# A change to a kernel

A Trainium2 kernel in raw Bass. Each change is traced through the code before it is run; then its result is given, and at the end why.

## The inputs

From the reference program:

~~~python
D_MODEL = 1024
BATCH = 1
SEQ = 256
DEPTH = 2
CTX_LEN = 256
GRID_W = 64
N_HEADS = 8
QK_NOPE = 64
QK_ROPE = 32
QK_DIM = QK_NOPE + QK_ROPE
V_DIM = 64
Q_LORA = 384
KV_LORA = 256
ROPE_BASE = 10000.0
Q_BLOCK = 128
ATTN_W = N_HEADS * V_DIM
ATTN_SCALE = QK_DIM ** -0.5
POOL_WINDOWS = (2, 4, 8, 16)
POOL_GROUPS = 4
POOL_GC = 128
POOL_W = POOL_GROUPS * POOL_GC
FFT_GROUPS = 4
FFT_GC = 128
FFT_W = FFT_GROUPS * FFT_GC
N_BRANCH = 3
OFF_Q = 0
OFF_KV = OFF_Q + Q_LORA
OFF_KR = OFF_KV + KV_LORA
OFF_POOL = OFF_KR + QK_ROPE
OFF_FFT = OFF_POOL + POOL_W
OFF_GATE = OFF_FFT + FFT_W
IN_COLS = OFF_GATE + N_BRANCH * D_MODEL
D_FF = 2816
N_EXPERTS = 8
TOP_K = 2
D_FF_EXPERT = 2816
N_DENSE = (DEPTH + 1) // 2
N_MOE = DEPTH // 2
EPS = 1e-6
kernel_name = "hybrid_mla_pool_fourier_moe_dit"
_drawn_inputs = setup_inputs
def setup_inputs(seed: int = 0) -> dict:
    key = jax.random.key(seed)
    ks = iter(jax.random.split(key, 40))
    D = D_MODEL
    def nrm(shape, scale):
        return jax.random.normal(next(ks), shape, jnp.float32) * scale
    def gain(shape):
        return 1.0 + nrm(shape, 0.02)
    return {
        'x': nrm((BATCH, SEQ, D), 1.0),
        'c': nrm((BATCH, D), 1.0),
        'ctx': nrm((BATCH, CTX_LEN, D), 1.0),
        'c_ctx': nrm((D,), 1.0),
        'w_mod': nrm((DEPTH, D, 6 * D), 0.5 * D ** -0.5),
        'b_mod': nrm((DEPTH, 6 * D), 0.02),
        'g_norm1': gain((DEPTH, D)),
        'w_in': nrm((DEPTH, D, IN_COLS), D ** -0.5),
        'b_gate': nrm((DEPTH, N_BRANCH * D), 0.02),
        'g_q': gain((DEPTH, Q_LORA)),
        'w_uq': nrm((DEPTH, Q_LORA, N_HEADS, QK_DIM), Q_LORA ** -0.5),
        'g_kv': gain((DEPTH, KV_LORA)),
        'w_ukv': nrm((DEPTH, KV_LORA, N_HEADS, QK_NOPE + V_DIM), KV_LORA ** -0.5),
        'w_pool': nrm((DEPTH, POOL_GROUPS, POOL_GC, POOL_GC), POOL_GC ** -0.5),
        's_pool': 1.0 + nrm((DEPTH, POOL_W), 0.1),
        'w_oa': nrm((DEPTH, ATTN_W, D), ATTN_W ** -0.5),
        'w_ob': nrm((DEPTH, POOL_W, D), POOL_W ** -0.5),
        'w_oc': nrm((DEPTH, FFT_W, D), FFT_W ** -0.5),
        'w_out': nrm((DEPTH, D, D), D ** -0.5),
        'g_norm2': gain((DEPTH, D)),
        'ffn_w1': nrm((N_DENSE, D, D_FF), D ** -0.5),
        'ffn_w3': nrm((N_DENSE, D, D_FF), D ** -0.5),
        'ffn_w2': nrm((N_DENSE, D_FF, D), D_FF ** -0.5),
        'moe_router': nrm((N_MOE, D, N_EXPERTS), D ** -0.5),
        'moe_bias': nrm((N_MOE, N_EXPERTS), 0.01),
        'moe_w1': nrm((N_MOE, N_EXPERTS, D, D_FF_EXPERT), D ** -0.5),
        'moe_w3': nrm((N_MOE, N_EXPERTS, D, D_FF_EXPERT), D ** -0.5),
        'moe_w2': nrm((N_MOE, N_EXPERTS, D_FF_EXPERT, D), D_FF_EXPERT ** -0.5),
        'g_final': gain((D,)),
    }
def setup_inputs(seed=0):
    import zlib
    import numpy as np
    out = dict(_drawn_inputs(seed))
    spreads = {}
    factors = {'ctx': 3.38,
     'g_norm1': 5.706,
     'b_gate': 8.0,
     'g_q': 8.0,
     'g_kv': 8.0,
     'g_norm2': 3.626,
     'moe_bias': 3.604,
     'g_final': 2.732}
    for name, (base, spread) in spreads.items():
        noise = np.random.default_rng([zlib.crc32(name.encode()), seed]).standard_normal(out[name].shape)
        drawn = base * np.exp(spread * noise) if base else spread * noise
        out[name] = __import__('jax').numpy.asarray(drawn.astype(out[name].dtype))
    for name, factor in factors.items():
        out[name] = (out[name] * factor).astype(out[name].dtype)
    return out
~~~

## The kernel

This version passes the check below. Parts that the changes do not touch are left out, as marked.

~~~python
import concourse.bass as bass
from concourse import mybir
from concourse.alu_op_type import AluOpType as ALU
ACT = mybir.ActivationFunctionType
F32 = mybir.dt.float32
F32R = mybir.dt.float32r
I32 = mybir.dt.int32
U32 = mybir.dt.uint32
AX = mybir.AxisListType.X
P = 128
D = 1024
KD = D // P
SEQ = 256
# ... lines 14 to 23 left out
KKV = KV_LORA // P
SCALE = float(QK) ** -0.5
GROUPS = 4
PAD = 8
# ... lines 28 to 33 left out
EXPERTS = 8
# ... lines 35 to 39 left out
SPLIT = 3
DIRECT = 3
DENSE_STAGE = 3
DENSE_SPLIT = 2
# ... lines 44 to 52 left out
CHUNKS = FF // CW
# ... lines 54 to 56 left out
SLOTS = 128
LINE = 512
MOE_UNITS = EXPERTS * UNITS
assert UNITS % STAGE == 0 and UNITS % SPLIT == 0 and EXPERTS % PAIR == 0
SCATTER_AT = (1, 2)
GATHER_AT = (4, 6)
def split_stream():
    tiles = []
    for layer in range(DEPTH):
# ... lines 66 to 68 left out
        if layer == 0:
            for half, ks in enumerate(DOWN):
# ... lines 71 to 74 left out
class Walk:
    def __init__(self):
        self.first, self.step, at, ends = {}, {}, 0, set()
        for key, n in split_stream():
            pair = [p for p in TOGETHER if key in p]
            step = 2 if pair else 1
            start = at - n + 1 if pair and key == pair[0][1] else at
            self.first[key], self.step[key] = start, step
            at += n
            last = start + step * (n - 1)
            ends.add(last)
# ... lines 86 to 91 left out
        self.number = {b: n + 1 for n, b in enumerate(self.marks)}
    def block(self, key, k):
        return self.first[key] + self.step[key] * k
# ... lines 95 to 100 left out
EARLY_MODS = KD
# ... lines 102 to 110 left out
def mod_plan():
    plan = {("start", 0): START_UNITS // 2, ("start", 1): START_UNITS // 2}
    plan |= {("in", 0, j): n for j, n in enumerate((1, 1, 1, 1, 1, 1, 0, 0, 0, 0, 1, 0, 1, 0))}
# ... lines 114 to 141 left out
    "gate": KD * BRANCHES, "o_full": KD * BRANCHES, "o_used": KD * BRANCHES, "y_add": 2 * KD,
    "y_hi": KD, "y_lo": KD, "x_mix": KD,
}
_CHUNKS = EXPERTS * CHUNKS
# ... lines 146 to 152 stand in the diff
def expert_steps(x):
    for c in range(CHUNKS):
        cc = x * CHUNKS + c
        for n, kind in enumerate(STEPS):
            if cc == 0 and kind == "w":
                continue
            yield (3 * cc - 1 + n if cc else n), cc, c, kind
def load_order(walk, direct_at):
    out, seen = [], set()
    def add(item):
        if item not in seen:
            seen.add(item)
            out.append(item)
    def tile(*key):
        for u in range(walk.first[key] // SPLIT_BLOCKS, walk.first[key + ("end",)] // SPLIT_BLOCKS + 1):
            add(("s", u))
    for layer in range(DEPTH):
# ... lines 170 to 173 left out
        for key in [("pool", layer), ("v", layer), ("head", layer, 0)]:
            add(("d", direct_at[key]))
        for m in range(KD * BRANCHES):
            tile("gate", layer, m)
            if m % 4 == 2 and m < 2 * (HEADS - 1):
                add(("d", direct_at[("head", layer, m // 4 + 1)]))
            add(("d", direct_at[("proj", layer, m // 2)]))
        for j in range(KD):
            tile("out", layer, j)
        if layer == 0:
            for half, ks in enumerate(DOWN):
# ... lines 185 to 191 left out
def build(nc, A):
    walk = Walk()
    direct = direct_stream()
    direct_at = {key: n for n, key in enumerate(direct)}
# ... lines 196 to 215 left out
    ones = fixed.take("ones", [P, P])
    ident = fixed.take("ident", [P, P])
    iota = fixed.take("iota", [P, P])
    before = fixed.take("before", [P, P])
# ... lines 220 to 231 left out
    router = fixed.take("router", [P, KD, EXPERTS])
    r_bias = fixed.take("r_bias", [P, EXPERTS])
# ... lines 234 to 323 left out
    htok = Region(max(ex.at, nr.at))
    htok_hi = htok.take("htok_hi", [P, 2, D], F32R)
    htok_lo = htok.take("htok_lo", [P, 2, D], F32R)
    rt_logit = htok.take("rt_logit", [P, 2, EXPERTS])
    rt_top = htok.take("rt_top", [P, 2, 8])
    rt_index = htok.take("rt_index", [P, 2, 8], U32)
    rt_indexf = htok.take("rt_indexf", [P, 2, 8])
    rt_one = htok.take("rt_one", [P, 2, 2, EXPERTS])
    rt_w = htok.take("rt_w", [P, 2, 5])
    comb = htok.take("comb", [P, 2, 2 * EXPERTS])
    mask = htok.take("mask", [P, 2, EXPERTS])
    posm = htok.take("posm", [P, 2, 2, 2 * EXPERTS])
    most = htok.take("most", [P, 1])
    most_i = htok.take("most_i", [P, 1], I32)
    sel = htok.take("sel", [P, 2, SLOTS], F32R)
    selT = htok.take("selT", [P, 2, SEQ], F32R)
    xg_hi = htok.take("xg_hi", [P, 2, KD, SLOTS], F32R)
    xg_lo = htok.take("xg_lo", [P, 2, KD, SLOTS], F32R)
    w_slot = htok.take("w_slot", [P, 2])
    xrow = htok.take("xrow", [P, D])
# ... lines 344 to 352 left out
    ps = [nc.alloc_psum_tensor(f"ps{b}", [P, 512], F32) for b in range(8)]
    def hslot(k, n):
        slots = KD * SEQ // n
        return hf[:, :, :].rearrange("p k t -> p (k t)")[:, (k % slots) * n:(k % slots) * n + n]
    sems = {}
    def S(name):
        if name not in sems:
            sems[name] = nc.alloc_semaphore(name)
        return sems[name]
# ... lines 362 to 393 left out
    def passed(name, p):
        return FIRST_PASS[name] * p
# ... lines 396 to 399 left out
    def nth(tag):
        return [t for t, _ in norms].index(tag)
# ... lines 402 to 413 left out
    def _(sp):
# ... lines 415 to 472 left out
        sp.wait_ge(S("most_ready"), 1)
# ... lines 474 to 481 left out
    def _(act):
# ... lines 483 to 508 left out
        def root(tag, first):
            n = T - first
            act.wait_ge(S("norm_var"), nth(tag) + 1)
            act.activation(std[:, 0:n // P], var[:, 0:n // P], ACT.Sqrt).then_inc(S("norm_std"), 1)
        def norm(tag, first):
# ... lines 514 to 526 left out
            def hi(k):
                act.wait_ge(S("norm_hf"), 2 * KD * nth(tag) + len(parts) * (k + 1))
                act.activation(h_hi[:, k, first:T], hslot(k, n), ACT.Copy).then_inc(S("norm_hhi"), 1)
            act.wait_ge(S("norm_coef"), 2 * nth(tag) + 2)
            for k in range(KD):
                act.wait_ge(S("norm_nt"), KD * nth(tag) + k + 1)
                if k >= slots:
                    act.wait_ge(S("norm_hlo"), KD * nth(tag) + k - slots + 1)
# ... lines 535 to 547 left out
        for layer in range(DEPTH):
            lc = c0(layer)
            if layer == 0:
# ... lines 551 to 553 left out
                for g in range(EARLY_GROUPS):
                    act.wait_ge(S("mod_rows"), g + 1)
                    act.activation(m_rows[:, g * GC:(g + 1) * GC], ps[2 + g][0:2, :], ACT.Copy).then_inc(S("m_rows"), 1)
# ... lines 557 to 559 left out
            for j, name in enumerate(TILES):
# ... lines 561 to 565 left out
                src = ps[j % 2][:, 0:T - a]
                if name.startswith("kv"):
                    dst = pkv[:, int(name[2]), a:T]
                elif name.startswith("q"):
                    dst = pq[:, int(name[1]), a:T]
                elif name.startswith("fft"):
                    dst = pf[:, int(name[3]), a:T]
                else:
                    if name == "pool0":
                        act.wait_ge(S("pads"), earlier("pads", layer) + 1)
                    dst = pool_in[:, int(name[4]), a // SEQ:2, PAD:PAD + SEQ]
                    src = src.rearrange("p (s t) -> p s t", t=SEQ)
                act.activation(dst, src, ACT.Copy).then_inc(S("in_evac"), 1)
                if name == "q2":
                    for i in range(KKV + KQ):
# ... lines 581 to 585 left out
                        rows = pkv[:, i, :] if i < KKV else pq[:, i - KKV, s0:T]
                        act.activation(lsq[:, i % 2, s0:T], rows, ACT.Square).then_inc(S("lsq"), 1)
# ... lines 588 to 592 left out
            for n in range(GROUPS * len(streams(layer))):
# ... lines 594 to 596 left out
                act.activation(fg[:, n % 2, :], ps[2 + n % 2][:, :], ACT.Copy).then_inc(S("fg"), 1)
# ... lines 598 to 601 left out
            def query_rows(h):
                act.wait_ge(S("qk_full"), qk_full(layer, "q", h))
                at = head_at(h)[0]
                act.activation(qT[at:at + NOPE, h % 2, lc:T], ps[7][at:at + NOPE, 0:T - lc], ACT.Copy).then_inc(S("qk_rows"), 1)
            def key_rows(h):
# ... lines 607 to 610 left out
                act.activation(kT[at:at + NOPE, h % 2, :], ps[7][at:at + NOPE, :], ACT.Copy).then_inc(S("qk_rows"), 1)
            for t in range(T // P):
# ... lines 613 to 615 left out
                act.activation(v_rows(t), ps[2 + t % 2][:, :], ACT.Copy).then_inc(S("v_sb"), 1)
            todo = items(layer)
            per = len(todo) // HEADS
            def exps(n):
# ... lines 620 to 623 left out
                act.activation(prob[:, n % 2, 0:keys], ps[2 + n % 2][:, 0:keys], ACT.Exp, scale=SCALE,
                               bias=stat[:, 1, n % 4:n % 4 + 1], accum_out=stat[:, 2, n % 4:n % 4 + 1])\
                    .then_inc(S("prob"), 1)
            def probs_t(n):
# ... lines 628 to 631 left out
                act.activation(pT[:, n % 2, 0:keys], ps[4 + n % 2][:, 0:keys], ACT.Copy).then_inc(S("pT"), 1)
# ... lines 633 to 660 left out
            def merged_hi(j):
                act.wait_ge(S("y_add"), earlier("y_add", layer) + KD + j + 1)
                act.activation(ym_hi[:, j, lc:T], yacc[:, j, lc:T], ACT.Copy, scale=0.5).then_inc(S("y_hi"), 1)
# ... lines 664 to 674 left out
            if layer == 0:
                def hidden_hi(i):
# ... lines 677 to 679 left out
                    act.activation(u_hi[:, i % USLOTS, :], fu[:, i % 2, :], ACT.Copy).then_inc(S("u_hi"), 1)
                for half, ks in enumerate(DOWN):
                    for i in ks:
                        split_hi(walk.units_up_to("upu", i) + 1)
                        act.wait_ge(S("walked"), walk.tile("upg", i))
                        if i == 0:
                            act.wait_ge(S("norm_hlo"), KD * nth("n2_0") + KD)
# ... lines 687 to 691 left out
                    for j in range(KD):
                        split_hi(walk.units_up_to("down", half, j) + 1)
                        if half == 1:
                            square("n1_1", 0, j)
# ... lines 696 to 705 stand in the diff
                act.wait_ge(S(f"e_in{w % STAGE}"), passed("e_in", p) + v0 * 16 + 16 * (w // STAGE + 1))
                act.wait_ge(used, passed("e_used", p) + v0 * STAGE + (w + 1))
                act.activation(ehi[:, w % SPLIT, :], estage[:, w % STAGE, :], ACT.Copy).then_inc(S("e_hi_done"), 1)
            def gathered_rows(e, x):
# ... lines 710 to 715 stand in the diff
                    act.activation(xg_hi[:, x % 2, 4 * f:4 * f + 4, :], ps[5 + f][:, :].rearrange("p (k s) -> p k s", s=SLOTS), ACT.Copy)\
                        .then_inc(S("xg_hi"), 1)
            def turned_select(e, x):
                act.wait_ge(S("st_full"), passed("st_full", p) + e + (x + 1))
                act.activation(selT[:, x % 2, :], ps[7][:, 0:SEQ], ACT.Copy).then_inc(S("selT"), 1)
                act.activation(w_slot[:, x % 2:x % 2 + 1], ps[7][:, SEQ:SEQ + 1], ACT.Copy).then_inc(S("w_slot"), 1)
            def hidden_hi(c_, pc):
                act.wait_ge(S("tr_full"), passed("tr_full", p) + c_ + (pc + 1))
                act.activation(ehT_hi[:, pc % 2, :, :], ps[2][:, pc % 2 * 256:pc % 2 * 256 + 256].rearrange("p (b s) -> p b s", s=SLOTS), ACT.Copy)\
                    .then_inc(S("ehT_hi"), 1)
            def rows_hi(e, x, v0, w):
                act.wait_ge(used, passed("e_used", p) + v0 * STAGE + (SPLIT + w + 1))
# ... lines 728 to 731 left out
                for f in range(2):
                    act.activation(y_rows[:, 2 * f:2 * f + 2, 0:SEQ], ps[3 + f][:, :].rearrange("p (a c) -> p a c", a=2), ACT.Copy,
                                   scale=w_slot[:, (x - 1) % 2:(x - 1) % 2 + 1]).then_inc(S("y_hi_e"), 1)
            def expert(e, v0, c_, x):
                for w, cc, c, kind in expert_steps(x):
                    if kind == "ga":
                        if x + 1 < EXPERTS and c == GATHER_AT[0] + 1:
                            gathered_rows(e, x + 1)
                        if x + 1 < EXPERTS and c == GATHER_AT[1] + 1:
                            gathered_hi(e, x + 1)
                            turned_select(e, x + 1)
# ... lines 743 to 748 stand in the diff
                        rows_hi(e, x, v0, w)
# ... lines 750 to 761 stand in the diff
            expert(0, 0, 0, 0)
            with act.Fori(0, EXPERTS // PAIR - 1) as e2:
                for x in (1, 2):
                    expert(e2 * PAIR, e2 * (PAIR * UNITS // STAGE), e2 * (PAIR * CHUNKS), x)
            expert(0, 0, 0, EXPERTS - 1)
            act.activation(warm[:, p:p + 1], ones[:, 0:1], ACT.Sqrt)
# ... lines 768 to 770 left out
            act.wait_ge(used, passed("e_used", p) + SPLIT + MOE_UNITS)
        def last_rows_hi(tag):
            slot = w_slot[:, (EXPERTS - 1) % 2:(EXPERTS - 1) % 2 + 1]
            for f in range(2):
                act.activation(y_rows[:, 2 * f:2 * f + 2, 0:SEQ], ps[3 + f][:, :].rearrange("p (a c) -> p a c", a=2), ACT.Copy, scale=slot)\
# ... lines 776 to 778 left out
        with act.If(most_r[0] > SLOTS):
# ... lines 780 to 786 left out
    def _(dve):
        split_at = [0]
        def split_lo(upto):
            while split_at[0] < min(upto, walk.units):
                u = split_at[0]
                dve.wait_ge(S("hi_done"), u + 1)
                dve.tensor_tensor(wlo[:, u % DENSE_SPLIT, :, :], stage[:, u % DENSE_STAGE, :].rearrange("p (b c) -> p b c", c=P),
                                  whi[:, u % DENSE_SPLIT, :, :], ALU.subtract).then_inc(S("lo_done"), 1)
                split_at[0] += 1
        def inverse_root(tag, first):
            n = T - first
            dve.wait_ge(S("norm_ss"), summed(tag))
            dve.tensor_scalar(var[:, 0:n // P], bank(tag)[:, 0:n // P], 1.0 / D, EPS, ALU.mult, ALU.add).then_inc(S("norm_var"), 1)
            dve.wait_ge(S("norm_std"), 1 * nth(tag) + 1)
            dve.reciprocal(rstd[:, 0:n // P], std[:, 0:n // P]).then_inc(S("norm_rstd"), 1)
            dve.wait_ge(S("norm_rstd"), 1 * nth(tag) + 1)
            for t in range(n // P):
                ins = dve.tensor_scalar(diag[:, t, :], ident[:, :], rstd[:, t:t + 1], None, ALU.mult)
            ins.then_inc(S("norm_diag"), 1)
        def add_square(tag, first, k):
            n = T - first
            dve.wait_ge(S("norm_sq"), KD * nth(tag) + k + 1)
# ... lines 809 to 811 left out
            dve.tensor_tensor(sq[:, 0, 0:n], sq[:, 0, 0:n], sq[:, square_slot(tag, k), 0:n], ALU.add).then_inc(S("norm_add"), 1)
        def norm(tag, first):
# ... lines 814 to 816 left out
            dve.wait_ge(S("norm_all"), nth(tag) + 1)
            if tag == "fin":
                for g in range(2):
                    dve.tensor_tensor(nt[:, g, :].rearrange("p (a t) -> p a t", a=2), xT[:, 4 * g:4 * g + 2, SEQ:T],
                                      bank(tag)[:, 0:SEQ].unsqueeze(1).to_broadcast([P, 2, SEQ]), ALU.mult).then_inc(S("fin_nt"), 1)
# ... lines 822 to 825 left out
            def lo(k):
                dve.wait_ge(S("norm_hhi"), KD * nth(tag) + k + 1)
                dve.tensor_tensor(h_lo[:, k, first:T], hslot(k, n), h_hi[:, k, first:T], ALU.subtract)\
                    .then_inc(S("norm_hlo"), 1)
            parts = 2 if first == 0 else 1
            for k in range(KD):
                if k >= 2:
                    dve.wait_ge(S("norm_hf"), 2 * KD * nth(tag) + parts * (k - 1))
                dve.tensor_tensor(nt[:, k % 2, 0:n], xT[:, k, first:T], ps[6][:, 0:n], ALU.mult).then_inc(S("norm_nt"), 1)
                if k >= 2:
                    lo(k - 2)
            lo(KD - 2)
            lo(KD - 1)
        def coefs(layer, i):
            for s in (0, 1):
# ... lines 841 to 844 left out
                dve.scalar_tensor_tensor(coef[:, 2 * layer + i, s, :], mod[:, layer, s, at:at + KD], 1.0,
                                         gains[:, 2 * layer + i, :], ALU.add, ALU.mult)\
                    .then_inc(S("norm_coef"), 1)
        def turned_mods():
            rows = ps[7][:, 0:2 * EARLY_MODS].rearrange("p (j s) -> p j s", s=2)
            for s in (0, 1):
                dve.tensor_tensor(mod[:, 0, s, 0:EARLY_MODS], rows[:, :, s], b_mod[:, 0, 0:EARLY_MODS], ALU.add).then_inc(S("mods"), 1)
        def mods(layer, first, last):
            dve.wait_ge(S("mod_unit"), unit[0])
            for s in (0, 1):
                upto = min(last, 2 * KD) if layer == 1 and s == 0 else last
                dve.tensor_tensor(mod[:, layer, s, first:upto], mod[:, layer, s, first:upto], b_mod[:, layer, first:upto],
                                  ALU.add).then_inc(S("mods"), 1)
        unit = [0]
        def cond_rows(times):
            dve.wait_ge(S("crow_t"), times)
            dve.scalar_tensor_tensor(crow[:, :, :], crow[:, :, :], 1.0, gw[:, :, :], ALU.add, ALU.mult).then_inc(S("crow"), 1)
            dve.wait_ge(S("crow"), times)
        def mod_units(*key):
            for _ in range(mod_plan().get(key, 0)):
                u = unit[0]
                if u < START_UNITS:
                    if u % (START_UNITS // 2) == 0:
                        dve.wait_ge(S(f"start_in{u // (START_UNITS // 2)}"), 16 * START_UNITS // 2)
                    rows = mw_b[:, u, :]
                else:
                    at = u - START_UNITS
                    dve.wait_ge(S(f"mod_in{at % 2}"), 16 * (at // 2 + 1))
                    rows = gw[:, at % 2, :]
# ... lines 874 to 876 left out
                for s in mod_streams(layer, j):
                    dst = rows if s == 1 else junk[key[0]][:, :]
                    ins = dve.scalar_tensor_tensor(dst, rows, 0.5, crow[:, s, :], ALU.mult, ALU.mult,
# ... lines 880 to 900 left out
        for layer in range(DEPTH):
            lc = c0(layer)
            norm(f"n1_{layer}", 0)
            for j, name in enumerate(TILES):
# ... lines 905 to 921 left out
                if name == "fft2":
# ... lines 923 to 927 left out
                    for i in range(KKV + KQ):
                        s0 = 0 if i < KKV else lc
                        rows = pkv[:, i, :] if i < KKV else pq[:, i - KKV, s0:T]
# ... lines 931 to 960 left out
            def row_max(n):
                _, _, keys = todo[n]
                dve.wait_ge(S("s_full"), earlier("s_full", layer) + n + 1)
                dve.tensor_reduce(stat[:, 0, n % 4:n % 4 + 1], ps[2 + n % 2][:, 0:keys], AX, ALU.max).then_inc(S("max"), 1)
# ... lines 965 to 1022 left out
            def merged_lo(j):
                dve.wait_ge(S("y_hi"), earlier("y_hi", layer) + j + 1)
                dve.scalar_tensor_tensor(ym_lo[:, j, lc:T], yacc[:, j, lc:T], 0.5, ym_hi[:, j, lc:T], ALU.mult, ALU.subtract)\
# ... lines 1026 to 1032 left out
            for j in range(KD):
# ... lines 1034 to 1037 left out
                for s in streams(layer):
                    at = s * SEQ
                    ins = dve.scalar_tensor_tensor(xT[:, j, at:at + SEQ], ps[4 + j % 2][:, at - lc:at - lc + SEQ],
                                                   mod[:, layer, s, 2 * KD + j:2 * KD + j + 1],
                                                   xT[:, j, at:at + SEQ], ALU.mult, ALU.add)
# ... lines 1043 to 1052 left out
            if layer == 0:
                for half, ks in enumerate(DOWN):
                    for i in ks:
# ... lines 1056 to 1063 left out
                        dve.tensor_tensor(u_lo[:, i % USLOTS, :], fu[:, i % 2, :], u_hi[:, i % USLOTS, :], ALU.subtract)\
# ... lines 1065 to 1068 left out
                    for j in range(KD):
# ... lines 1070 to 1075 left out
                        for s in (0, 1):
                            at = s * SEQ
                            ins = dve.scalar_tensor_tensor(xT[:, j, at:at + SEQ], ps[4 + j % 2][:, at:at + SEQ],
                                                           mod[:, 0, s, 5 * KD + j:5 * KD + j + 1],
                                                           xT[:, j, at:at + SEQ], ALU.mult, ALU.add)
# ... lines 1081 to 1085 left out
                coefs(1, 1)
        chain = [0]
        def step(ins):
            chain[0] += 1
# ... lines 1090 to 1112 stand in the diff
            for t in range(2):
                step(dve.tensor_scalar(rt_w[:, t, 2:3], rt_w[:, t, 1:2], 1.0, None, ALU.add))
                step(dve.reciprocal(rt_w[:, t, 3:4], rt_w[:, t, 2:3]))
                step(dve.tensor_tensor(rt_w[:, t, 4:5], rt_w[:, t, 1:2], rt_w[:, t, 3:4], ALU.mult))
                step(dve.tensor_scalar(comb[:, t, 0:EXPERTS], rt_one[:, t, 0, :], rt_w[:, t, 3:4], None, ALU.mult))
                step(dve.scalar_tensor_tensor(comb[:, t, 0:EXPERTS], rt_one[:, t, 1, :], rt_w[:, t, 4:5], comb[:, t, 0:EXPERTS], ALU.mult, ALU.add))
        def experts(p):
            def lo(v0, w):
                dve.wait_ge(S("e_hi_done"), passed("e_hi_done", p) + v0 * STAGE + (w + 1))
                dve.tensor_tensor(elo[:, w % SPLIT, :], estage[:, w % STAGE, :], ehi[:, w % SPLIT, :], ALU.subtract)\
                    .then_inc(S("e_lo_done"), 1)
            def select(e, x):
                if x or p:
# ... lines 1126 to 1131 stand in the diff
                    dve.tensor_tensor(xg_lo[:, x % 2, 4 * f:4 * f + 4, :], ps[5 + f][:, :].rearrange("p (k s) -> p k s", s=SLOTS),
                                      xg_hi[:, x % 2, 4 * f:4 * f + 4, :], ALU.subtract).then_inc(S("xg_lo"), 1)
            def hidden_lo(c_, pc):
                dve.wait_ge(S("ehT_hi"), passed("ehT_hi", p) + c_ + (pc + 1))
                dve.tensor_tensor(ehT_lo[:, pc % 2, :, :], ps[2][:, pc % 2 * 256:pc % 2 * 256 + 256].rearrange("p (b s) -> p b s", s=SLOTS),
                                  ehT_hi[:, pc % 2, :, :], ALU.subtract).then_inc(S("ehT_lo"), 1)
            def rows_lo(e, x):
                slot = w_slot[:, (x - 1) % 2:(x - 1) % 2 + 1]
                dve.wait_ge(S("w_slot"), passed("w_slot", p) + e + x)
                for f in range(2):
                    dve.wait_ge(S("y_hi_e"), passed("y_hi_e", p) + e * 2 + (2 * x + f - 1))
                    dve.scalar_tensor_tensor(y_rows[:, 4 + 2 * f:6 + 2 * f, 0:SEQ], ps[3 + f][:, :].rearrange("p (a c) -> p a c", a=2), slot,
                                             y_rows[:, 2 * f:2 * f + 2, 0:SEQ], ALU.mult, ALU.subtract).then_inc(S("y_lo_e"), 1)
            def add_rows(e, x, k4):
                dve.wait_ge(S("sc_full"), passed("sc_full", p) + e * 4 + (4 * x + k4 + 1))
                for i in range(2):
                    kk = 2 * k4 + i
                    dve.scalar_tensor_tensor(xT[:, kk, SEQ:T], ps[5 + k4 % 2][:, i * SEQ:(i + 1) * SEQ],
                                             mod[:, 1, 1, 5 * KD + kk:5 * KD + kk + 1], xT[:, kk, SEQ:T],
                                             ALU.mult, ALU.add).then_inc(S("x_add"), 1)
            def expert(e, v0, c_, x):
                for w, cc, c, kind in expert_steps(x):
                    if kind == "ga":
# ... lines 1155 to 1157 left out
                        if x + 1 < EXPERTS and c == GATHER_AT[1] + 1:
                            gathered_lo(e, x + 1)
                        if cc >= 1:
                            hidden_lo(c_, cc - 1)
                    if kind == "gb":
                        dve.wait_ge(S("et"), passed("et", p) + c_ + (cc + 1))
                        dve.tensor_tensor(eu[:, cc % 2, :], et[:, cc % 2, :], ps[cc % 2][:, CW:2 * CW], ALU.mult).then_inc(S("eu"), 1)
                    if kind == "w" and c == 0:
                        rows_lo(e, x)
                    if kind == "w" and x + 1 < EXPERTS and c == SCATTER_AT[1] + 1:
                        select(e, x + 1)
                    if w + SPLIT < MOE_UNITS:
# ... lines 1170 to 1181 stand in the diff
            expert(0, 0, 0, 0)
            with dve.Fori(0, EXPERTS // PAIR - 1) as e2:
                for x in (1, 2):
                    expert(e2 * PAIR, e2 * (PAIR * UNITS // STAGE), e2 * (PAIR * CHUNKS), x)
# ... lines 1186 to 1188 left out
        def last_rows_lo(tag):
            slot = w_slot[:, (EXPERTS - 1) % 2:(EXPERTS - 1) % 2 + 1]
            for f in range(2):
                dve.wait_ge(S(f"{tag}_hi"), f + 1)
                dve.scalar_tensor_tensor(y_rows[:, 4 + 2 * f:6 + 2 * f, 0:SEQ], ps[3 + f][:, :].rearrange("p (a c) -> p a c", a=2), slot,
                                         y_rows[:, 2 * f:2 * f + 2, 0:SEQ], ALU.mult, ALU.subtract).then_inc(S(f"{tag}_lo"), 1)
        def last_adds(tag):
            for k4 in range(KD // 2):
                dve.wait_ge(S(f"{tag}_sc"), k4 + 1)
                for i in range(2):
                    kk = 2 * k4 + i
                    dve.scalar_tensor_tensor(xT[:, kk, SEQ:T], ps[5 + k4 % 2][:, i * SEQ:(i + 1) * SEQ],
                                             mod[:, 1, 1, 5 * KD + kk:5 * KD + kk + 1], xT[:, kk, SEQ:T],
                                             ALU.mult, ALU.add).then_inc(S(f"{tag}_add"), 1)
        most_r = []
        experts(0)
        with dve.If(most_r[0] > SLOTS):
# ... lines 1206 to 1212 left out
    def _(pool):
# ... lines 1214 to 1219 left out
        for layer in range(DEPTH):
# ... lines 1221 to 1226 left out
            pool.wait_ge(S("norm_hlo"), KD * nth(f"n1_{layer}") + KD)
            pool.memset(pool_in[:, :, :, :], 0.0).then_inc(S("pads"), 1)
            n = [0]
            def step(ins):
                n[0] += 1
                ins.then_inc(S("win"), 1)
                pool.wait_ge(S("win"), earlier("win", layer) + n[0])
# ... lines 1234 to 1236 left out
            for g in range(GROUPS):
                pool.wait_ge(S("in_evac"), earlier("in_evac", layer) + 5 + GROUPS + g + 1)
                rows = pool_in[:, g, s0:2, :]
                src = rows
                for a in range(g + 1):
                    reach = 1 << a
                    start = (2 << a) - 1
                    dst = win[:, a % 2, s0:2, :]
                    step(pool.tensor_tensor(dst[:, :, start:PW], src[:, :, start:PW], src[:, :, start - reach:PW - reach], ALU.add))
                    src = dst
                at = PAD + (1 << g) - 1
                dst = win[:, (g + 1) % 2, s0:2, 0:SEQ]
                for s in range(s0, 2):
                    step(pool.tensor_tensor(win[:, (g + 1) % 2, s, 0:SEQ], win[:, g % 2, s, at:at + SEQ], inv_n[:, g, :], ALU.mult))
                if g == 0:
                    pool.wait_ge(S("lnorm"), earlier("lnorm", layer) + KKV + KQ)
                pool.tensor_tensor(mixed[:, 0, g, lc:T].rearrange("p (s t) -> p s t", t=SEQ), dst, rows[:, :, PAD:PAD + SEQ], ALU.subtract)\
# ... lines 1254 to 1261 left out
    def _(pe):
        at = [0]
        def block_passes(out, key, k, rhs_hi, rhs_lo, first, last):
# ... lines 1265 to 1269 left out
            hi, lo = whi[:, u % DENSE_SPLIT, i, :], wlo[:, u % DENSE_SPLIT, i, :]
            pe.matmul(out, hi, rhs_hi, start=first, stop=False)
# ... lines 1272 to 1302 left out
        def added_squares(tag, first):
            pe.wait_ge(S("norm_add"), added(tag, KD - 2))
            sum_squares(tag, first, 0, True, False)
            pe.wait_ge(S("norm_sq"), KD * nth(tag) + KD)
            sum_squares(tag, first, KD - 1, False, True).then_inc(S("norm_ss"), 1)
        def everywhere(tag, first):
            pe.wait_ge(S("norm_diag"), nth(tag) + 1)
# ... lines 1310 to 1319 left out
        for layer in range(DEPTH):
            lc = c0(layer)
            for j, name in enumerate(TILES):
# ... lines 1323 to 1328 left out
                for k in range(KD):
                    if j == 0:
                        pe.wait_ge(S("norm_hlo"), KD * nth(f"n1_{layer}") + k + 1)
# ... lines 1332 to 1412 left out
            def scores(n):
                h, q, keys = todo_a[n]
                rows = head_at(h)[2]
# ... lines 1416 to 1501 left out
            if layer == 0:
                for half, ks in enumerate(DOWN):
                    for i in ks:
# ... lines 1505 to 1511 left out
                        for w, k in order:
                            if i == 0:
                                pe.wait_ge(S("norm_hlo"), KD * nth("n2_0") + k + 1)
                            block_passes(ps[2 * w + i % 2][:, :], (("upg", "upu")[w], i), k, h_hi[:, k, :], h_lo[:, k, :], k == 0, k == KD - 1)
                    for j in range(KD):
# ... lines 1517 to 1520 left out
                        for n, i in enumerate(ks):
                            if j == 0:
                                pe.wait_ge(S("u_lo"), i + 1)
                            block_passes(ps[4 + j % 2][:, :], ("down", half, j), n, u_hi[:, i % USLOTS, :], u_lo[:, i % USLOTS, :], n == 0, n == len(ks) - 1)
                added_squares("n1_1", 0)
                everywhere("n1_1", 0)
# ... lines 1527 to 1563 stand in the diff
                        if f == 0:
                            pe.wait_ge(S("sel"), passed("sel", p) + e * 2 + 2 * (x + 1))
                        if x >= 2:
                            pe.wait_ge(S("x_add"), passed("x_add", p) + e * KD + KD * (x - 1))
                        for t in range(2):
                            for n, rows in enumerate((htok_hi, htok_lo)):
                                ins = pe.matmul(ps[5 + f][:, :], sel[:, t, :], rows[:, t, f * 512:f * 512 + 512],
# ... lines 1571 to 1582 stand in the diff
                    pe.wait_ge(S("selT"), passed("selT", p) + e + x)
                    pe.wait_ge(S("w_slot"), passed("w_slot", p) + e + x)
                for t in range(2):
                    pe.transpose(ps[7][:, t * P:(t + 1) * P], sel[:, t, :].bitcast(F32), ident[:, :])
                for t in range(2):
                    ins = pe.matmul(ps[7][:, SEQ:SEQ + 1], sel[:, t, :].bitcast(F32), one_of(comb[:, t, :], e, x), start=(t == 0), stop=(t == 1))
                ins.then_inc(S("st_full"), 1)
            def turn(c_, pc):
                pe.wait_ge(S("eu"), passed("eu", p) + c_ + (pc + 1))
                for i in range(2):
                    ins = pe.transpose(ps[2][:, pc % 2 * 256 + i * P:pc % 2 * 256 + (i + 1) * P], eu[:, pc % 2, i * P:(i + 1) * P], ident[:, :])
                ins.then_inc(S("tr_full"), 1)
            def split_unit(v0, w):
                pe.wait_ge(S("e_lo_done"), passed("e_lo_done", p) + v0 + (STAGE + w + 1))
                return ehi[:, w % SPLIT, :], elo[:, w % SPLIT, :]
            def up(cc, x, v0, w, second):
                hi, lo = split_unit(v0, w)
                for i in range(4):
                    kk = i + 4 * second
                    o = ps[cc % 2][:, :]
                    cols = slice(i * 512, i * 512 + 512)
                    pe.matmul(o, xg_hi[:, x % 2, kk, :], hi[:, cols], start=(kk == 0), stop=False)
                    pe.matmul(o, xg_hi[:, x % 2, kk, :], lo[:, cols], start=False, stop=False)
                    ins = pe.matmul(o, xg_lo[:, x % 2, kk, :], hi[:, cols], start=False, stop=(kk == KD - 1))
                ins.then_inc(used, 1)
            def down(c_, pc, c, v0, w):
                hi, lo = split_unit(v0, w)
                pe.wait_ge(S("ehT_lo"), passed("ehT_lo", p) + c_ + (pc + 1))
                for i in range(2):
                    a_hi, a_lo = ehT_hi[:, pc % 2, i, :], ehT_lo[:, pc % 2, i, :]
                    first, last = c == 0 and i == 0, c == CHUNKS - 1 and i == 1
                    for f in range(2):
                        cols = slice(i * D + f * 512, i * D + f * 512 + 512)
                        pe.matmul(ps[3 + f][:, :], a_hi, hi[:, cols], start=first, stop=False)
                        pe.matmul(ps[3 + f][:, :], a_hi, lo[:, cols], start=False, stop=False)
                    for f in range(2):
                        cols = slice(i * D + f * 512, i * D + f * 512 + 512)
                        ins = pe.matmul(ps[3 + f][:, :], a_lo, hi[:, cols], start=False, stop=last)
                ins.then_inc(used, 1)
            def scatter(e, x, fills):
# ... lines 1623 to 1625 left out
                for k4 in fills:
                    if k4 < 2:
                        pe.wait_ge(S("xg_lo"), passed("xg_lo", p) + e * 2 + (2 * x + k4 + 1))
# ... lines 1629 to 1634 left out
                        pe.matmul(o, y_rows[:, kk // 2, at:at + P], selT[:, (x - 1) % 2, :], start=True, stop=False)
                        ins = pe.matmul(o, y_rows[:, 4 + kk // 2, at:at + P], selT[:, (x - 1) % 2, :], start=False, stop=True)
                    ins.then_inc(S("sc_full"), 1)
            def expert(e, v0, c_, x):
# ... lines 1639 to 1650 stand in the diff
                    else:
                        if c == 1:
                            if x >= 1:
                                pe.wait_ge(S("y_lo_e"), passed("y_lo_e", p) + e * 2 + 2 * x)
                            elif p == 1:
                                pe.wait_ge(S("fx_lo"), 2)
                        down(c_, cc - 1, (c - 1) % CHUNKS, v0, w)
                        if x >= 1 and c in SCATTER_AT:
# ... lines 1659 to 1666 stand in the diff
            with pe.Fori(0, EXPERTS // PAIR - 1) as e2:
                for x in (1, 2):
                    expert(e2 * PAIR, e2 * (PAIR * UNITS), e2 * (PAIR * CHUNKS), x)
            expert(0, 0, 0, EXPERTS - 1)
            turn(0, EXPERTS * CHUNKS - 1)
# ... lines 1672 to 1688 left out
        def last_squares(k):
            pe.wait_ge(S("norm_sq"), KD * nth("fin") + k + 1)
# ... lines 1691 to 1695 left out
        with pe.If(most_r[0] > SLOTS):
# ... lines 1697 to 1706 left out
def _constants():
# ... lines 1708 to 1728 left out
    for g, w in enumerate((2, 4, 8, 16)):
# ... lines 1730 to 1732 left out
    out = {
        "ones": np.ones((P, P)), "ident": np.eye(P), "iota": np.tile(np.arange(P), (P, 1)),
        "before": np.triu(np.ones((P, P)), 1), "rope": rope, "dft_c": dft_c, "dft_l": dft_l, "inv_n": inv_n,
# ... lines 1736 to 1840 left out
~~~

## The check

Each version is built for the chip and then run in the instruction-level simulator with its race detector on. The run must end, and the outputs must be finite and agree with the reference within bounds. A version can fail by a data race, a semaphore race, a deadlock, NaN or inf, wrong values, a read of memory that it has not written, or a refusal by the build. The simulator fills memory that was never written with NaN and refuses most reads of bytes that still belong to an earlier tile. The race detector takes semaphore waits and drains, with what follows from them, as order. Queue order serves between TensorE's matmuls and transposes, except in the row-tile case below; on another engine it does not order a compute instruction's write after an earlier compute instruction's read, whatever the distance. It also counts as data races, when nothing orders them, two engines on one PSUM bank and 32-partition quadrant, reads included; two matmuls from different row tiles of one tiling mode into one bank and quadrant; and two Pool instructions in which different Q7 cores both read or both write the same 16 partitions, the cores being counted from each operand's start partition. A wait on an engine's compute instruction covers its earlier compute instructions. Most reads of SBUF or PSUM bytes last written under another tensor's name are refused, padding included.

## Change 1, to the kernel above

~~~diff
--- before.py
+++ after.py
@@ -146,7 +146,7 @@
 FIRST_PASS = {
     "e_in": 16 * MOE_UNITS // STAGE, "e_hi_done": MOE_UNITS, "e_lo_done": MOE_UNITS, "e_used": MOE_UNITS,
     "et": _CHUNKS, "eu": _CHUNKS, "tr_full": _CHUNKS, "ehT_hi": _CHUNKS, "ehT_lo": _CHUNKS,
-    "sel": 2 * EXPERTS, "ga_full": 2 * EXPERTS, "xrow": 2 * EXPERTS, "gt_full": 2 * EXPERTS, "xg_hi": 2 * EXPERTS, "xg_lo": 2 * EXPERTS,
+    "sel": 2 * EXPERTS, "ga_full": 2 * EXPERTS, "xrow": 2 * (EXPERTS - 1), "gt_full": 2 * EXPERTS, "xg_hi": 2 * EXPERTS, "xg_lo": 2 * EXPERTS,
     "st_full": EXPERTS, "selT": EXPERTS, "w_slot": EXPERTS,
     "y_hi_e": 2 * (EXPERTS - 1), "y_lo_e": 2 * (EXPERTS - 1), "sc_full": 4 * (EXPERTS - 1), "x_add": KD * (EXPERTS - 1),
 }
@@ -696,10 +696,8 @@
         for n in range(8):
             act.wait_ge(S("ht_full"), n + 1)
             dst = (htok_hi, htok_lo)[n // 4]
-            act.activation(dst[:, n // 2 % 2, n % 2 * 512:n % 2 * 512 + 512], ps[n % 2][:, :], ACT.Copy).then_inc(S("htok"), 1)
+            act.activation(dst[:, n // 2 % 2, n % 2 * 512:n % 2 * 512 + 512], ps[n % 3][:, :], ACT.Copy).then_inc(S("htok"), 1)
         act.sem_inc(S("e_used"), SPLIT)
-        act.wait_ge(S("rt_diff"), 2)
-        act.activation(rt_w[:, :, 1], rt_w[:, :, 0], ACT.Exp).then_inc(S("rt_exp"), 1)
         def experts(p):
             used = S("e_used")
             def hi(v0, w):
@@ -710,6 +708,10 @@
                 for f in range(2):
                     act.wait_ge(S("ga_full"), passed("ga_full", p) + e * 2 + (2 * x + f + 1))
                     act.activation(xrow[:, f * 512:f * 512 + 512], ps[5 + f][:, :], ACT.Copy).then_inc(S("xrow"), 1)
+            def first_hi(f):
+                act.wait_ge(S("ga_full"), passed("ga_full", p) + f + 1)
+                act.activation(xg_hi[:, 0, 4 * f:4 * f + 4, :], ps[3 + f][:, :].rearrange("p (k s) -> p k s", s=SLOTS), ACT.Copy)\
+                    .then_inc(S("xg_hi"), 1)
             def gathered_hi(e, x):
                 for f in range(2):
                     act.wait_ge(S("gt_full"), passed("gt_full", p) + e * 2 + (2 * x + f + 1))
@@ -743,6 +745,8 @@
                         if cc >= 1:
                             hidden_hi(c_, cc - 1)
                     if kind == "gb":
+                        if x == 0 and c == 2:
+                            turned_select(e, x)
                         act.wait_ge(used, passed("e_used", p) + v0 * STAGE + (SPLIT + w + 1))
                         act.activation(et[:, cc % 2, :], ps[cc % 2][:, 0:CW], ACT.Silu).then_inc(S("et"), 1)
                     if kind == "w" and c == 0:
@@ -750,12 +754,13 @@
                     if w + SPLIT < MOE_UNITS:
                         hi(v0, w + SPLIT)
             hi(0, 0)
-            gathered_rows(0, 0)
-            hi(0, 1)
-            gathered_hi(0, 0)
-            for w in range(2, SPLIT):
+            for f in range(2):
+                first_hi(f)
+            for w in range(1, SPLIT):
                 hi(0, w)
-            turned_select(0, 0)
+            if p == 0:
+                act.wait_ge(S("rt_diff"), 1)
+                act.activation(rt_w[:, :, 1], rt_w[:, :, 0], ACT.Exp).then_inc(S("rt_exp"), 1)
             if p == 0:
                 act.wait_ge(S("most_ready"), 1)
                 most_r.append(act.value_load(most_i[0:1, 0:1], min_val=0, max_val=SEQ))
@@ -1090,23 +1095,27 @@
             ins.then_inc(S("rt_step"), 1)
             dve.wait_ge(S("rt_step"), chain[0])
         dve.wait_ge(S("lg_full"), 1)
+        step(dve.tensor_tensor(rt_logit[:, :, :], ps[7][:, 0:2 * EXPERTS].rearrange("p (t e) -> p t e", t=2),
+                               r_bias[:, :].unsqueeze(1).to_broadcast([P, 2, EXPERTS]), ALU.add))
         for t in range(2):
-            step(dve.tensor_tensor(rt_logit[:, t, :], ps[(7, 3)[t]][:, 0:EXPERTS], r_bias[:, :], ALU.add))
             step(dve.max(rt_top[:, t, :], rt_logit[:, t, :]))
             step(dve.max_index(rt_index[:, t, :], rt_top[:, t, :], rt_logit[:, t, :]))
-            step(dve.tensor_copy(rt_indexf[:, t, :], rt_index[:, t, :]))
-            for r in range(2):
-                step(dve.tensor_scalar(rt_one[:, t, r, :], iota[:, 0:EXPERTS], rt_indexf[:, t, r:r + 1], None, ALU.is_equal))
-            dve.tensor_tensor(rt_w[:, t, 0:1], rt_top[:, t, 1:2], rt_top[:, t, 0:1], ALU.subtract).then_inc(S("rt_diff"), 1)
-            dve.tensor_tensor(mask[:, t, :], rt_one[:, t, 0, :], rt_one[:, t, 1, :], ALU.add).then_inc(S("mask"), 1)
+        step(dve.tensor_copy(rt_indexf[:, :, :], rt_index[:, :, :]))
+        step(dve.tensor_tensor(rt_one[:, :, :, :], iota[:, 0:EXPERTS].unsqueeze(1).unsqueeze(1).to_broadcast([P, 2, 2, EXPERTS]),
+                               rt_indexf[:, :, 0:2].unsqueeze(3).to_broadcast([P, 2, 2, EXPERTS]), ALU.is_equal))
+        dve.tensor_tensor(mask[:, :, :], rt_one[:, :, 0, :], rt_one[:, :, 1, :], ALU.add).then_inc(S("mask"), 1)
+        dve.tensor_tensor(rt_w[:, :, 0:1], rt_top[:, :, 1:2], rt_top[:, :, 0:1], ALU.subtract).then_inc(S("rt_diff"), 1)
+        dve.wait_ge(S("mask"), 1)
         step(dve.memset(posm[:, :, :, :], -1.0))
         dve.wait_ge(S("cnt_full"), 1)
         place = posm[:, 0, :, 0:EXPERTS]
         step(dve.scalar_tensor_tensor(place, ps[7][:, 32:48].rearrange("p (t e) -> p t e", t=2), 1.0, mask[:, :, :], ALU.add, ALU.mult))
         step(dve.tensor_scalar(place, place, 1.0, None, ALU.subtract))
-        step(dve.tensor_scalar(posm[:, 1, :, 0:EXPERTS], place, float(SLOTS), None, ALU.subtract))
-        step(dve.tensor_reduce(most[:, :], ps[7][:, 48:56], AX, ALU.max))
-        dve.tensor_copy(most_i[:, :], most[:, :]).then_inc(S("most_ready"), 1)
+        def most_of_all():
+            step(dve.tensor_scalar(posm[:, 1, :, 0:EXPERTS], place, float(SLOTS), None, ALU.subtract))
+            dve.wait_ge(S("most_full"), 1)
+            step(dve.tensor_reduce(most[:, :], ps[4][:, 0:EXPERTS], AX, ALU.max))
+            dve.tensor_copy(most_i[:, :], most[:, :]).then_inc(S("most_ready"), 1)
         def combine():
             dve.wait_ge(S("rt_exp"), 1)
             step(dve.memset(comb[:, :, :], 0.0))
@@ -1126,6 +1135,9 @@
                     dve.wait_ge(S("st_full"), passed("st_full", p) + e + x)
                 for t in range(2):
                     dve.tensor_scalar(sel[:, t, :], iota[:, :], one_of(posm[:, p, t, :], e, x), None, ALU.is_equal).then_inc(S("sel"), 1)
+            def first_lo(f):
+                dve.wait_ge(S("gt_full"), passed("gt_full", p) + f + 1)
+                dve.tensor_copy(xg_lo[:, 0, 4 * f:4 * f + 4, :], ps[5 + f][:, :].rearrange("p (k s) -> p k s", s=SLOTS)).then_inc(S("xg_lo"), 1)
             def gathered_lo(e, x):
                 for f in range(2):
                     dve.wait_ge(S("xg_hi"), passed("xg_hi", p) + e * 2 + (2 * x + f + 1))
@@ -1170,12 +1182,15 @@
                         lo(v0, w + SPLIT)
             select(0, 0)
             if p == 0:
+                most_of_all()
+            lo(0, 0)
+            for f in range(2):
+                first_lo(f)
+            for w in range(1, SPLIT):
+                lo(0, w)
+            if p == 0:
                 combine()
                 dve.sem_inc(S("comb"), 1)
-            lo(0, 0)
-            gathered_lo(0, 0)
-            for w in range(1, SPLIT):
-                lo(0, w)
             if p == 0:
                 dve.wait_ge(S("most_ready"), 1)
                 most_r.append(dve.value_load(most_i[0:1, 0:1], min_val=0, max_val=SEQ))
@@ -1527,37 +1542,50 @@
         for k in range(KD):
             pe.wait_ge(S("norm_hf"), 2 * KD * nth("n2_1") + k + 1)
             for t in range(2):
-                ins = pe.matmul(ps[(7, 3)[t]][:, 0:EXPERTS], hslot(k, SEQ)[:, t * P:(t + 1) * P], router[:, k, :], start=(k == 0), stop=(k == KD - 1))
+                ins = pe.matmul(ps[7][:, t * EXPERTS:(t + 1) * EXPERTS], hslot(k, SEQ)[:, t * P:(t + 1) * P], router[:, k, :],
+                                start=(k == 0 and t == 0), stop=(k == KD - 1 and t == 1))
         ins.then_inc(S("lg_full"), 1)
         def rows_by_token(fills):
             for n in fills:
                 part, t, f = n // 4, n // 2 % 2, n % 2
-                if n >= 2:
-                    pe.wait_ge(S("htok"), n - 1)
+                if n >= 3:
+                    pe.wait_ge(S("htok"), n - 2)
                 else:
                     pe.wait_ge(S("o_used"), earlier("o_used", 1) + NM)
                 src = (h_hi, h_lo)[part][:, :, :].bitcast(F32)
                 for i in range(4):
-                    ins = pe.transpose(ps[n % 2][:, i * P:(i + 1) * P], src[:, 4 * f + i, SEQ + t * P:SEQ + (t + 1) * P], ident[:, :])
+                    ins = pe.transpose(ps[n % 3][:, i * P:(i + 1) * P], src[:, 4 * f + i, SEQ + t * P:SEQ + (t + 1) * P], ident[:, :])
                 ins.then_inc(S("ht_full"), 1)
         pe.wait_ge(S("norm_hhi"), KD * nth("n2_1") + KD)
         rows_by_token(range(4))
-        pe.wait_ge(S("mask"), 2)
+        pe.wait_ge(S("norm_hlo"), KD * nth("n2_1") + KD)
+        rows_by_token(range(4, 6))
+        pe.wait_ge(S("mask"), 1)
         pe.matmul(ps[7][:, 32:40], before[:, :], mask[:, 0, :], start=True, stop=True)
         pe.matmul(ps[7][:, 40:48], before[:, :], mask[:, 1, :], start=True, stop=False)
-        pe.matmul(ps[7][:, 40:48], ones[:, :], mask[:, 0, :], start=False, stop=True)
-        pe.matmul(ps[7][:, 48:56], ones[:, :], mask[:, 0, :], start=True, stop=False)
-        pe.matmul(ps[7][:, 48:56], ones[:, :], mask[:, 1, :], start=False, stop=True).then_inc(S("cnt_full"), 1)
-        pe.wait_ge(S("norm_hlo"), KD * nth("n2_1") + KD)
-        rows_by_token(range(4, 8))
-        pe.wait_ge(S("htok"), 8)
-        pe.wait_ge(S("most_ready"), 1)
+        pe.matmul(ps[7][:, 40:48], ones[:, :], mask[:, 0, :], start=False, stop=True).then_inc(S("cnt_full"), 1)
+        pe.matmul(ps[4][:, 0:EXPERTS], ones[:, :], mask[:, 0, :], start=True, stop=False)
+        pe.matmul(ps[4][:, 0:EXPERTS], ones[:, :], mask[:, 1, :], start=False, stop=True).then_inc(S("most_full"), 1)
+        rows_by_token(range(6, 8))
         def experts(p):
             used = S("e_used")
             if p == 1:
                 pe.wait_ge(S("fx_add"), KD)
             else:
                 pe.sem_inc(S("sc_full"), 4)
+            def first_gather():
+                pe.wait_ge(S("sel"), passed("sel", p) + 2)
+                for f in range(2):
+                    if p == 0 and f == 1:
+                        pe.wait_ge(S("most_ready"), 1)
+                    for n, rows in enumerate((htok_hi, htok_lo)):
+                        if p == 0 and f == 0:
+                            pe.wait_ge(S("htok"), 4 * (n + 1))
+                        for k in range(4):
+                            for t in range(2):
+                                ins = pe.matmul(ps[3 + 2 * n + f][:, k * SLOTS:(k + 1) * SLOTS], rows[:, t, (4 * f + k) * P:(4 * f + k + 1) * P], sel[:, t, :],
+                                                start=(t == 0), stop=(t == 1))
+                        ins.then_inc(S(("ga_full", "gt_full")[n]), 1)
             def gather(e, x, part):
                 for f in range(2):
                     if part == 0:
@@ -1571,12 +1599,13 @@
                                                 start=(t == 0 and n == 0), stop=(t == 1 and n == 1))
                         ins.then_inc(S("ga_full"), 1)
                     else:
-                        pe.wait_ge(S("xrow"), passed("xrow", p) + e * 2 + (2 * x + f + 1))
+                        pe.wait_ge(S("xrow"), passed("xrow", p) + e * 2 + (2 * x + f - 1))
                         for k in range(4):
                             ins = pe.transpose(ps[5 + f][:, k * SLOTS:(k + 1) * SLOTS], xrow[:, (4 * f + k) * P:(4 * f + k + 1) * P], ident[:, :])
                         ins.then_inc(S("gt_full"), 1)
-                if part == 0:
-                    return
+                if part == 1:
+                    turned_select(e, x)
+            def turned_select(e, x):
                 if x == 0 and p == 0:
                     pe.wait_ge(S("comb"), 1)
                 else:
@@ -1639,12 +1668,17 @@
                 for w, cc, c, kind in expert_steps(x):
                     if kind == "ga":
                         if c == 0:
-                            pe.wait_ge(S("xg_hi"), passed("xg_hi", p) + e * 2 + 2 * (x + 1))
-                            pe.wait_ge(S("xg_lo"), passed("xg_lo", p) + e * 2 + 2 * (x + 1))
+                            pe.wait_ge(S("xg_hi"), passed("xg_hi", p) + e * 2 + (2 * (x + 1) if x else 1))
+                            pe.wait_ge(S("xg_lo"), passed("xg_lo", p) + e * 2 + (2 * (x + 1) if x else 1))
                         if cc >= 2:
                             pe.wait_ge(S("eu"), passed("eu", p) + c_ + (cc - 1))
                         up(cc, x, v0, w, 0)
                     elif kind == "gb":
+                        if cc == 0:
+                            pe.wait_ge(S("xg_hi"), passed("xg_hi", p) + 2)
+                            pe.wait_ge(S("xg_lo"), passed("xg_lo", p) + 2)
+                        if x == 0 and c == 2:
+                            turned_select(e, x)
                         if cc >= 1:
                             turn(c_, cc - 1)
                         up(cc, x, v0, w, 1)
@@ -1659,8 +1693,7 @@
                             scatter(e, x, (0, 1) if c == SCATTER_AT[0] else (2, 3))
                         if x + 1 < EXPERTS and c in GATHER_AT:
                             gather(e, x + 1, GATHER_AT.index(c))
-            gather(0, 0, 0)
-            gather(0, 0, 1)
+            first_gather()
             if p == 0:
                 most_r.append(pe.value_load(most_i[0:1, 0:1], min_val=0, max_val=SEQ))
             expert(0, 0, 0, 0)
~~~

### Trace

**1. Hunks, in order.**
- `FIRST_PASS["xrow"]` drops from 16 to 14.
- ACT `htok` copies read `ps[n % 3]`, and the early `rt_diff`/Exp pair is removed.
- ACT gains `first_hi` (`ps[3+f]` to `xg_hi[:,0]`).
- ACT runs `turned_select(e, x)` at "gb" of expert 0, c==2.
- ACT prologue becomes `hi(0,0)`, `first_hi`, `hi(0,1..2)`, Exp.
- DVE routing is batched over t. `rt_diff` and `mask` now reach 1. The maximum count is read from `ps[4]` behind the new `most_full`.
- DVE gains `first_lo` (`ps[5+f]` to `xg_lo[:,0]`), and its prologue is reordered.
- PE puts both logit groups in `ps[7]`, rotates the row transposes over three banks, and puts the counts in `ps[7]` and `ps[4]`.
- PE gains `first_gather` into `ps[3..6]`, an `xrow` wait lowered by 2, a split-out `turned_select`, and split `xg_hi`/`xg_lo` waits.

**2. `xrow` counts.** ACT now runs `gathered_rows` only for x+1 = 1..7, which gives 14 increments per pass. The PE wait is `e*2 + (2*x + f - 1)`.
- x=1, f=0 waits 1; f=1 waits 2.
- In the loop with e=2, x=2, f=1 (expert 4) it waits 4+4=8, which is the eighth increment.
- Expert 7, f=1 waits 14. The second pass adds 14.

Rewriting `xrow` for expert 2 waits on that expert's `ga_full`, a PE increment later than expert 1's transposes, so the earlier reads are covered. The counts agree.

**3. Logits sharing `ps[7]`.** The start flag is `start=(k == 0 and t == 0)`. It clears the bits of the bank. t=0 then writes columns 0:8, and t=1 at k=0 finds its bits clear in 8:16 and overwrites. Later k accumulate on both. The Trainium skill names this idiom (PSUM page): first flag only on the first matmul in the bank, groups on disjoint columns. Does the missing stop on t=0 matter? The skill says the last flag has no effect, and the bank's final matmul carries it anyway. DVE reads 0:16 after `lg_full`, which sits on that final matmul.

**4. Routing operands.** `rt_logit` adds one PSUM view [P,2,8] to a broadcast bias, so there is a single PSUM input. The `is_equal` has shape [P,2,2,8]:
- iota has free steps 0,0,1.
- `rt_indexf` has steps 8,1,0.
- the output is dense.

That is three free dimensions, within the three-pattern form. Each dependent operation uses `step`, which waits for completion. `mask` and `rt_diff` both read finished values. `dve.wait_ge(S("mask"), 1)` precedes the later DVE read of `mask`. ACT's Exp waits `rt_diff` 1, the only increment.

**5. Row transposes over three banks.** n=3 reuses `ps[0]` and waits `htok` 1, the copy of n=0. n=5 waits 3, the copy of n=2 from `ps[2]`. n=7 waits 5, the copy of n=4 from `ps[1]`.

Is the first write to `ps[2]` ordered after earlier readers? PE first waits `norm_hhi` for all of n2_1. That covers earlier ACT work, and ACT waited `norm_nt`, so earlier DVE work through that product is covered too. The attention and projection reads lie before it. n=4 and n=5 read `h_lo` after the moved `norm_hlo` wait. This closes.

**6. Counts.** PE waits `mask` 1, which follows DVE's logit read, then writes `ps[7][:,32:48]`. Columns 40:48 start and are then accumulated by the adjacent matmul, so their bits are set. `cnt_full` is on the last one. The maximum goes to `ps[4]`, a different bank from the one DVE is reading. `ps[4]`'s last older readers are DVE residual adds, earlier than `mask`. `most_of_all` waits `most_full`.

Can `first_gather` overwrite `ps[4]` under the reduce? `ps[3+2*n+f]` equals 4 only for n=0, f=1, and at f==1 PE waits `most_ready`, issued after the reduce's step. That closes it, and also orders PE's `value_load` of `most_i`.

**7. `first_gather` arithmetic and banks.** Output [feature, slot] is `rows.T @ sel`, with K the 128 tokens, M=128, N=128. Four column groups share a bank, each with t=0 then t=1 adjacent. The next group's start clears bits but not data, and earlier groups are finished. The order is `ps[3]`, `ps[5]`, then `ps[4]`, `ps[6]`. The hi half goes to `xg_hi`, the lo half to `xg_lo`. At most one token matches a slot, so the sums keep the two-part value without a new split. Both operands are F32R tensors.

Who wrote `htok_hi`, `htok_lo`? ACT: `4 * (n + 1)` waits 4 for hi and 8 for lo. `sel` waits 2. `ps[6]`'s last reader, the norm product on DVE, is before `sel`. In pass 1 `fx_add` KD follows DVE's reads of `ps[3..6]`, and DVE's lo rows had waited on ACT's hi rows.

**8. Consumption.** `first_hi(f)` waits `ga_full` f+1 and `first_lo(f)` waits `gt_full` f+1; each PE trip increments one of each, in that order. ACT and DVE therefore read different banks. At cc=0 "ga" PE waits for 1 of each, and `up` uses kk 0..3, exactly f=0. At "gb" it waits 2 before kk 4..7. `down` into `ps[3+f]` comes at c=1, after `xg_hi` 2, so ACT has finished. Expert 1's gather into `ps[5+f]` at c=4 comes after `xg_lo` 2. `ps[2]` is reused by `turn` after `htok` 8.

**9. Prologue for a cycle.**
- PE: transposes 0..5, counts, transposes 6..7, gather.
- ACT: eight copies, then `hi(0,0)`, whose use count comes from its own `sem_inc` of 3.
- DVE: `select`, maximum, `lo(0,0)`, which needs only ACT's `hi(0,0)`, then `first_lo`, which needs PE. PE's f=1 needs `most_ready`, already issued before `lo(0,0)`.
- ACT then does `hi` for units 1 and 2 and Exp. DVE does `lo` 1 and 2, then `combine`, which waits `rt_exp`.

Exp waits only for `rt_diff`, long done. There is no cycle.

**10. `turned_select` for expert 0 at c=2.** PE waits `comb` in pass 0, and 8 of `selT`/`w_slot` in pass 1. It writes `ps[7]`, whose DVE reads precede `sel`. ACT waits `st_full` 1 at the same step.

Does ACT block PE before that point? The steps are cc=0: w=0,1; cc=1: w=2,3,4; cc=2: "ga" w=5, "gb" w=6. Before w=6 ACT has issued `hi(8)`, waiting for 9 = 3 + 6 uses, i.e. units 0..5. PE finishes unit 5 before its "gb", so it arrives.

`sel` is next overwritten at "w", c=3, after DVE waits `st_full` 1. Expert 1's `turned_select` at c=6 waits `selT` 1 and `w_slot` 1. Scatter of expert 0's rows runs only in expert 1, far after `selT`. The call inside `gather` for part 1 resolves, since the function is defined before any call runs.

**11. Moved `posm[:,1]` write.** `select(0,0)` in pass 0 reads `posm[:,0]`, and the later write is to the other half and is stepped. `comb` is still fully set before `sem_inc`. In pass 1 the guard `p == 0` skips Exp, maximum and `combine`, and `first_gather` needs only the `sel` count 16+2.

**12. Weighing.** No fault was found. The riskiest new access is `first_gather` writing `ps[4]` while DVE may be reducing the counts there; `pe.wait_ge(S("most_ready"), 1)` at f==1 orders it. The early "ga" start on half of `xg` is closed by the extra wait at "gb". Remaining doubt lies in left-out lines of bank use, though the norm and `sel` waits cover every earlier reader seen. The forecast is a pass.

Verdict before the run: it passes the check (chance of passing: 85 in 100).

### Result

The version passed the check. It also gave the right result on a Trainium2 chip.

## Why change 1 passed

A near version failed with a data race:

~~~text
PsumBankConflict: PSUM bank conflict (core 0): DVE READ(ps7) and the earlier PE WRITE(ps7) both use PSUM bank 7, partitions 0-31, and nothing orders them: the earlier instruction is PE instruction #4647 and engine DVE is only synchronized with PE instructions through #4645.
Prior Instruction I-13892 :  PE Matmult out=[dt.float32@ps7_set+48:[[512, 128], [1, 8]]] in=[dt.float32@mask_136_set+8:[[16, 128], [1, 8]], dt.float32@ones_51_set:[[128, 128], [1, 128]]] start_tensor_calc=False stop_tensor_calc=True tile_size=(128, 128) tile_position=(0, 0)  update:S[most_full]++1
[cut]
~~~

From that version to this one (the hunks that bear on the fault; 3 others are left out):

~~~diff
--- before.py
+++ after.py
@@ -1115,5 +1115,5 @@
             step(dve.tensor_scalar(posm[:, 1, :, 0:EXPERTS], place, float(SLOTS), None, ALU.subtract))
             dve.wait_ge(S("most_full"), 1)
-            step(dve.tensor_reduce(most[:, :], ps[7][:, 48:56], AX, ALU.max))
+            step(dve.tensor_reduce(most[:, :], ps[4][:, 0:EXPERTS], AX, ALU.max))
             dve.tensor_copy(most_i[:, :], most[:, :]).then_inc(S("most_ready"), 1)
         def combine():
@@ -1565,6 +1565,6 @@
         pe.matmul(ps[7][:, 40:48], before[:, :], mask[:, 1, :], start=True, stop=False)
         pe.matmul(ps[7][:, 40:48], ones[:, :], mask[:, 0, :], start=False, stop=True).then_inc(S("cnt_full"), 1)
-        pe.matmul(ps[7][:, 48:56], ones[:, :], mask[:, 0, :], start=True, stop=False)
-        pe.matmul(ps[7][:, 48:56], ones[:, :], mask[:, 1, :], start=False, stop=True).then_inc(S("most_full"), 1)
+        pe.matmul(ps[4][:, 0:EXPERTS], ones[:, :], mask[:, 0, :], start=True, stop=False)
+        pe.matmul(ps[4][:, 0:EXPERTS], ones[:, :], mask[:, 1, :], start=False, stop=True).then_inc(S("most_full"), 1)
         rows_by_token(range(6, 8))
         def experts(p):
@@ -1577,4 +1577,6 @@
                 pe.wait_ge(S("sel"), passed("sel", p) + 2)
                 for f in range(2):
+                    if p == 0 and f == 1:
+                        pe.wait_ge(S("most_ready"), 1)
                     for n, rows in enumerate((htok_hi, htok_lo)):
                         if p == 0 and f == 0:
~~~

The tight spot is the pair of count matmuls that only the overflow test needs. DVE is released by `cnt_full`, which now sits on the matmul into `ps[7][:, 40:48]`, and then reads `ps[7][:,32:48]`. Meanwhile PE goes on to the pair carrying `most_full`. `pe.matmul(ps[4][:, 0:EXPERTS], ones[:, :], mask[:, 1, :], ...)` puts that pair in another bank.

The near version kept it in `ps[7][:, 48:56]`. Its message names PE #4647, output `ps7_set+48`, update `S[most_full]++1`, with DVE synchronised only through #4645, likely the `cnt_full` matmul. The DVE reader is not printed; it is likely the `place` operation. Disjoint columns do not help: the message states the bank and partition rule, and the Trainium skill (PSUM page) says two engines on one bank and quadrant collide.

The kernel before the change was safe because `cnt_full` came after all the count matmuls.

Moving the maximum to `ps[4]` opens one new risk, `first_gather` writing `ps[4]` at f=1 under the reduce. `pe.wait_ge(S("most_ready"), 1)` before that trip closes it.

The trace in hindsight. The forecast was right. Step 6 decided it: it notes "a different bank from the one DVE is reading" and closes the later overwrite of `ps[4]` with `most_ready`, since 3+2*0+1 = 4. The recounts hold: `xrow` 14 per pass, `htok` waits 1, 3 and 5 for n = 3, 5 and 7, and `hi(8)` waiting for 9 = 3 + 6 uses. Step 7's pass-1 order through `fx_add` and step 10's step numbers rest partly on left-out lines, as does the claim about older readers of `ps[2]`, `ps[4]` and `ps[6]`. For the paths that were run, the pass settles those in the simulator; the chip run shows only a right result.

To carry over. When a semaphore is moved to an earlier matmul so that a reader starts sooner, check whether the matmuls left after it still write the bank that reader reads, whatever the columns. If they move to another bank, check who overwrites that bank next.
